# A change to a kernel

A Trainium2 kernel in raw Bass. Each change is traced through the code before it is run; then its result is given, and at the end why.

## The inputs

From the reference program:

~~~python
D_MODEL = 1024
BATCH = 1
SEQ = 1024
DEPTH = 1
DEC_BATCH = 8
DEC_SEQ = 8
PAST_LEN = 1024
PAGE_SIZE = 128
D_CONV = D_MODEL // 2
CONV_WIDTH = 3
N_HEADS = 8
HEAD_DIM = 64
D_ATT = N_HEADS * HEAD_DIM
D_FF = 4 * D_MODEL
Q_BLOCK = 128
RMS_EPS = 1e-6
SB_BIAS_INIT = -8.0
SPLIT_POINTS = (D_CONV, 2 * D_CONV, 3 * D_CONV,
                3 * D_CONV + D_ATT, 3 * D_CONV + 2 * D_ATT, 3 * D_CONV + 3 * D_ATT,
                3 * D_CONV + 3 * D_ATT + D_MODEL)
D_IN = 3 * D_CONV + 3 * D_ATT + 2 * D_MODEL
kernel_name = "hybrid_shortconv_stickbreaking_step"
_drawn_inputs = setup_inputs
def setup_inputs(seed: int = 0) -> dict:
    key = jax.random.key(seed)
    ks = jax.random.split(key, 20)
    n_pages = PAST_LEN // PAGE_SIZE
    n_used = DEC_BATCH * n_pages
    n_pool = n_used + n_used // 4
    f32 = jnp.float32
    x_prompt = jax.random.normal(ks[0], (BATCH, SEQ, D_MODEL), f32)
    x_sample = jax.random.normal(ks[1], (DEC_BATCH, DEC_SEQ, D_MODEL), f32)
    cache_k = jax.random.normal(ks[2], (DEPTH, n_pool, PAGE_SIZE, N_HEADS, HEAD_DIM), f32)
    cache_v = jax.random.normal(ks[3], (DEPTH, n_pool, PAGE_SIZE, N_HEADS, HEAD_DIM), f32)
    state_conv = jax.random.normal(ks[4], (DEPTH, DEC_BATCH, CONV_WIDTH - 1, D_CONV), f32)
    page_table = jax.random.permutation(ks[5], n_pool)[:n_used].astype(jnp.int32).reshape(DEC_BATCH, n_pages)
    norm1_w = 1.0 + 0.02 * jax.random.normal(ks[6], (DEPTH, D_MODEL), f32)
    w_in = jax.random.normal(ks[7], (DEPTH, D_MODEL, D_IN), f32) * D_MODEL ** -0.5
    conv_w = jax.random.normal(ks[8], (DEPTH, CONV_WIDTH, D_CONV), f32) * CONV_WIDTH ** -0.5
    w_proj_conv = jax.random.normal(ks[9], (DEPTH, D_CONV, D_MODEL), f32) * D_CONV ** -0.5
    w_proj_attn = jax.random.normal(ks[10], (DEPTH, D_ATT, D_MODEL), f32) * D_ATT ** -0.5
    att_bias = SB_BIAS_INIT + 0.1 * jax.random.normal(ks[16], (DEPTH, N_HEADS), f32)
    w_out = jax.random.normal(ks[11], (DEPTH, D_MODEL, D_MODEL), f32) * D_MODEL ** -0.5
    norm2_w = 1.0 + 0.02 * jax.random.normal(ks[12], (DEPTH, D_MODEL), f32)
    w_up = jax.random.normal(ks[13], (DEPTH, D_MODEL, D_FF), f32) * D_MODEL ** -0.5
    w_down = jax.random.normal(ks[14], (DEPTH, D_FF, D_MODEL), f32) * D_FF ** -0.5
    norm_f_w = 1.0 + 0.02 * jax.random.normal(ks[15], (D_MODEL,), f32)
    return {"x_prompt": x_prompt, "x_sample": x_sample, "cache_k": cache_k, "cache_v": cache_v,
            "state_conv": state_conv, "page_table": page_table, "norm1_w": norm1_w, "w_in": w_in,
            "conv_w": conv_w, "w_proj_conv": w_proj_conv, "w_proj_attn": w_proj_attn,
            "att_bias": att_bias, "w_out": w_out,
            "norm2_w": norm2_w, "w_up": w_up, "w_down": w_down, "norm_f_w": norm_f_w}
def setup_inputs(seed=0):
    import zlib
    import numpy as np
    out = dict(_drawn_inputs(seed))
    spreads = {}
    factors = {'cache_k': 5.94,
     'cache_v': 4.694,
     'w_proj_attn': 4.687,
     'att_bias': 8.0,
     'norm2_w': 3.39,
     'norm_f_w': 2.846}
    for name, (base, spread) in spreads.items():
        noise = np.random.default_rng([zlib.crc32(name.encode()), seed]).standard_normal(out[name].shape)
        drawn = base * np.exp(spread * noise) if base else spread * noise
        out[name] = __import__('jax').numpy.asarray(drawn.astype(out[name].dtype))
    for name, factor in factors.items():
        out[name] = (out[name] * factor).astype(out[name].dtype)
    return out
~~~

## The kernel

This version passes the check below. Parts that the changes do not touch are left out, as marked.

~~~python
from contextlib import ExitStack
import concourse.bass as bass
from concourse import mybir
F32 = mybir.dt.float32
F32R = mybir.dt.float32r
I32 = mybir.dt.int32
ALU = mybir.AluOpType
ACT = mybir.ActivationFunctionType
P = 128
EPS = 1e-6
Z_MAX = 40.0
MASKED = -1e30
Q, K, V, C, U, B = range(6)
GRAN = 4
N_CONST = 2
N_COLS_IN = 6
N_EARLY, N_STEPS = 5, 79
CONV_STEPS = 7
def ds(start, size):
    return bass.ds(start, size)
def hybrid_layer(nc, x_prompt, x_sample, cache_k, cache_v, state_conv, page_table, norm1_w, w_in, conv_w,
                 w_proj_conv, w_proj_attn, att_bias, w_out, norm2_w, w_up, w_down, norm_f_w,
                 y_prompt, y_sample, k_prompt, v_prompt, conv_prompt, k_sample, v_sample, conv_sample):
    _, SEQ, D = x_prompt.shape
    NSEQ, NEW, _ = x_sample.shape
    _, N_POOL, PAGE, NH, HD = cache_k.shape
    N_PAGES = page_table.shape[1]
    DC = state_conv.shape[3]
    D_FF = w_up.shape[2]
    SMP = NSEQ * NEW
    NTOK = SEQ + SMP
    KT = D // P
    NB = SEQ // P
    NPAIR = NH * HD // P
    PAST = N_PAGES * PAGE
    KEYS = PAST + SMP
    NQ = D_FF // D
    NITER = NSEQ // 2
    assert PAGE == P and 2 * HD == P and DC == NPAIR * P and NB == 8 and PAST == 8 * P and 2 * NEW * NSEQ == P
    CH = [(0, 364), (364, 728), (728, NTOK)]
    COL = {Q: 3 * DC, K: 3 * DC + D // 2, V: 3 * DC + D, C: DC, U: 2 * DC, B: 0}
    COL_GC, COL_GA = 3 * DC + 3 * NH * HD, 3 * DC + 3 * NH * HD + D
# ... lines 43 to 53 left out
    def rows(w):
        return w.rearrange("o (k p) n -> p (o k) n", p=P)
    win, wpc, wpa, wo, wup, wdn = map(rows, (w_in, w_proj_conv, w_proj_attn, w_out, w_up, w_down))
    ctx = ExitStack()
    with ctx:
        cursor = [(nc.sbuf_base + 31) // 32 * 32]
        def place(name, shape, dt, at=None):
            size = 4
            for n in shape[1:]:
                size *= n
            off = cursor[0] if at is None else at
            if at is None:
                cursor[0] += (size + 31) // 32 * 32
            return nc.alloc_sbuf_tensor_at(name, shape, dt, offset=off)
        ident = place("ident", [P, P], F32)
        identr = place("identr", [P, P], F32R)
        ones = place("ones", [P, P], F32)
        diag_cap = place("diag_cap", [P, P], F32)
        new_cap = place("new_cap", [P, NITER * SMP], F32)
        bias_p = place("bias_p", [P, NH], F32)
        bias_s = place("bias_s", [P, 1], F32)
        N_OLD = 2 * NSEQ
        N_END = 2 + 2 * NSEQ
        AT_CW = NPAIR * N_OLD
        AT_W2 = AT_CW + 3 * NPAIR
        N_COL = AT_W2 + KT
# ... lines 80 to 88 left out
        WIDE = KT * NTOK
# ... lines 90 to 104 left out
        CW = 364
# ... lines 106 to 108 left out
        CWB = -(-4 * CW // 32) * 32
        XIN = r4 + 4 * NTOK + CWB
# ... lines 111 to 115 left out
        NY = 3
# ... lines 117 to 121 left out
        ks = place("ks", [P, NPAIR * SMP], F32)
        vs = place("vs", [SMP, NPAIR * P], F32)
# ... lines 124 to 127 left out
        NV = 2 + SEQ + NSEQ * (2 + NEW)
        vcu = place("vcu", [P, NV], F32)
        NZ, NT = 4, 2
# ... lines 131 to 134 left out
        stage = [place(f"stage{s}", [P, GRAN * P], F32) for s in range(2)]
        otmp = place("otmp", [P, 2 * P], F32)
        ends = place("ends", [P, NPAIR * N_END], F32)
        assert cursor[0] <= nc.sbuf_usable_end, cursor[0] - nc.sbuf_usable_end
        cursor[0] = scratch
        cache = [place(f"cache{s}", [P, GRAN * NPAIR * P], F32) for s in range(4)]
        ROWS = NPAIR * 2 * NEW
        NWIN = 2 * NPAIR
        WIN = P + 2 * NEW
        qblk = place("qblk", [P, NWIN * WIN], F32)
        kct = [place(f"kct{s}", [P, NPAIR * 512], F32) for s in range(2)]
        zs_c = place("zs_c", [P, KEYS], F32)
        sp_s = place("sp_s", [P, KEYS], F32)
        swT = place("swT", [P, (N_PAGES + 1) * P], F32)
        so = [place(f"so{s}", [ROWS, NPAIR * P], F32) for s in range(2)]
        end_rows = place("end_rows", [NPAIR * N_END, P], F32)
        assert cursor[0] <= nc.sbuf_usable_end, cursor[0] - nc.sbuf_usable_end
        cursor[0] = r2
        xr = place("xr", [P, (NB + 1) * D], F32)
        sq0 = place("sq0", [P, D], F32)
        w1b = place("w1b", [P, D], F32)
        def f32(t):
            return t.bitcast(F32)
        def blocks(t, n=P):
            return t.rearrange("p (k n) -> p k n", n=n)
        ps = ctx.enter_context(nc.psum_tensor("ps", [P, 8 * 512], F32))
        X_BANK = [2 + 2 * (b % 3) for b in range(NB + 1)]
        def bank(b, a=0, e=512):
            return ps[:, b * 512 + a:b * 512 + e]
        ZB, TURN, AVB = 3, 5, 7
        credits = []
        def sem(name, credit=0):
            s = ctx.enter_context(nc.semaphore(name))
            if credit:
                credits.append((s, credit))
            return s
        consts_in = sem("consts_in")
        const_step = sem("const_step")
        w1_in, bias_in = sem("w1_in"), sem("bias_in")
# ... lines 174 to 198 left out
        ends_made, ends_turned, end_rows_made, ends_out = (sem(n) for n in ("ends_made", "ends_turned", "end_rows_made", "ends_out"))
        page_in = [sem(f"page_in{s}") for s in range(4)]
        page_used = sem("page_used", 4)
        qblk_zero, qblk_made = sem("qblk_zero"), sem("qblk_made")
        s_turned = sem("s_turned")
# ... lines 204 to 206 left out
        s_zc = sem("s_zc", 1)
        s_exp, s_sp, s_suffix, s_arg, s_w = (sem(n) for n in ("s_exp", "s_sp", "s_suffix", "s_arg", "s_w"))
        swt_made = sem("swt_made")
        so_full, so_copied, so_made = sem("so_full"), sem("so_copied"), sem("so_made", 2)
# ... lines 211 to 227 left out
        UNITS = 2 * NB
        UNIT = [(h, t) for top in range(NB - 1, 0, -2) for h in range(2) for t in (top, top - 1)]
        def width(u):
            return (UNIT[u][1] + 1) * P
        def groups(u):
            n = width(u) // P
            return [(a, min(a + GRAN, n)) for a in range(0, n, GRAN)]
        def has(u):
            return 0 <= u < UNITS
        def is_pair_end(u):
            return has(u) and u % 2 == 1
# ... lines 239 to 259 left out
        FIRST, LAST = 2, UNITS + 3
        TAIL = UNITS - 1
        N_LATE = 8
        AHEAD = 0.95
        def work(n):
            return 4 * P + sum(width(u) for u in (n + 1, n - 1, n - 2, n - 3) if has(u))
        def nothing():
            pass
# ... lines 268 to 272 left out
            def dense_step():
                order.append(("dense", i, *next(dense)))
# ... lines 275 to 309 left out
        TURNS = [e for e in order if e[0] in ("k_out", "v_out", "turn")]
        turn_no = {e: n for n, e in enumerate(TURNS)}
        W_TURNS = [e for e in order if e[0] == "turn"]
        w_no = {e: n for n, e in enumerate(W_TURNS)}
        AVS = [e for e in order if e[0] == "av"]
        av_no = {e: n for n, e in enumerate(AVS)}
        assert UNITS % NZ == 0
        def both_turned(u, j):
            return av_no[("av", u[0], u[1] | 1, j)]
        N_DENSE = 18
        P1_DENSE = NPAIR * N_DENSE
        def chunk_read(eng, i, k, c):
            if k in (V, C):
                eng.wait_ge(dense_copied, i * 6 + 3 * (k - V) + c + 1)
            else:
                eng.wait_ge(dense_free, i * 12 + 3 * (k if k < V else k - 2) + c + 1 + 3)
        def bank_free(eng, i, k, c):
            if k == Q:
                eng.wait_ge(dense_free, i * 12 + c + 1)
            else:
                chunk_read(eng, i, k - 1, c)
        S_TURNS = 4 * GRAN + 3 + 2
        K_TURNS = 4 * GRAN
        BY_DVE = [t < 4 or t % 2 == 1 for t in range(4 * GRAN)]
        DVE_PAGES = sum(BY_DVE)
        ACT_PAGES = 4 * GRAN - DVE_PAGES
        def kct_copied(eng, j, t):
            if BY_DVE[t]:
                eng.wait_ge(kct_dve, j * DVE_PAGES + sum(BY_DVE[:t + 1]) + 2)
            else:
                eng.wait_ge(kct_act, j * ACT_PAGES + t + 1 - sum(BY_DVE[:t + 1]) + 2)
        def key_use(j):
            return 0 if isinstance(j, int) and j == 0 else j * 2 - 1
        def value_use(j, last):
            return 2 * NITER - 1 if last else j * 2 + 2
        def newest_keys(j, last):
            return j if last else j + 1
        def out_use(j):
            return 0 if isinstance(j, int) and j == 0 else j - 1
        def turns_before(j):
            return 0 if isinstance(j, int) and j == 0 else S_TURNS - K_TURNS
        def s_weights_turned(j, last):
            return j * S_TURNS + (K_TURNS if last else 2 * K_TURNS)
# ... lines 353 to 365 left out
        def apart(eng):
            eng.sem_inc(passed, 1)
        def p1a_done(eng):
            eng.wait_ge(o_made, NPAIR * NB)
            eng.wait_ge(dense_free, 12 * NPAIR + 3)
            eng.wait_ge(turned_used, len(AVS))
            for s in range(2):
                eng.wait_ge(stage_out[s], 48 * NPAIR + 1)
        block = ctx.enter_context(nc.Block())
        @block.sync
        def _(sp_):
            def weight_tile(slot, views, wait):
                sp_.wait_ge(w_split, wait)
                apart(sp_)
                dst = blocks(raw[slot])
                for half, view in enumerate(views):
                    sp_.dma_start(dst[:, half * 4:half * 4 + 4, :], view).then_inc(raw_in[slot], 16)
            def halves(w, k0, col):
                return [w[:, k0 + 4 * s:k0 + 4 * s + 4, ds(col, P)] for s in range(2)]
            sp_.dma_start(w1b[:, :], norm1_w.to_broadcast([P, D])).then_inc(w1_in, 16)
            for b in range(0, NB, 2):
                sp_.dma_start(blocks(xr, D)[:, b:b + 2, :], xp[:, b:b + 2, :]).then_inc(x_in[b // 2], 16)
            sp_.dma_start(xr[0:SMP, NB * D:(NB + 1) * D], xs).then_inc(x_in[NB // 2], 16)
            def store_rows(i, tile, j):
                s = (3 * (tile == V) + j) % 2
                sp_.wait_ge(stage_made, i * 6 + 3 * (tile == V) + j + 1)
                apart(sp_)
                prompt, sample = kv_out[tile]
                if j < 2:
                    sp_.dma_start(prompt[:, j * GRAN:(j + 1) * GRAN, ds(i * P, P)], blocks(stage[s])).then_inc(stage_out[s], 16)
                else:
                    sp_.dma_start(sample[:, ds(i * P, P)], stage[s][0:SMP, 0:P]).then_inc(stage_out[s], 16)
            def win_tile(n):
                if n < 6 * NPAIR:
                    i, k = n // 6, n % 6
                    weight_tile(k % 2, halves(win, 0, i * P + COL[k]), n + 1)
# ... lines 402 to 407 left out
                    store_rows(e[1], K, e[2])
                if e[0] == "v_out":
                    store_rows(e[1], V, e[2])
            with nc.allow_non_contiguous_dma(reason="small constants"):
                for n in range(P // NEW):
                    sp_.dma_start(bias_s[n * NEW:(n + 1) * NEW, :],
                                  att_bias[:, n % NH:n % NH + 1].to_broadcast([NEW, 1])).then_inc(bias_in, 16)
            sp_.wait_ge(consts_in, 16 * N_CONST)
            sp_.wait_ge(z_full, NPAIR * UNITS)
            def page_groups(j, src, use, first=False):
                for g in range(4):
                    if first and g == 2:
                        p1a_done(sp_)
                    sp_.wait_ge(page_used, use * 4 + g + 1)
                    apart(sp_)
                    numbers = [sp_.value_load(pages[0:1, ds(j * (2 * N_PAGES) + g * GRAN + n, 1)]) for n in range(GRAN)]
                    for n, page in enumerate(numbers):
                        sp_.dma_start(cache[g][:, n * NPAIR * P:(n + 1) * NPAIR * P].rearrange("p (o n) -> p o n", o=1),
                                      src[ds(page, 1), :, :].rearrange("o p n -> p o n")).then_inc(page_in[g], 16)
            page_groups(0, ck, 0, True)
            with sp_.Fori(0, NITER - 1) as j:
# ... lines 429 to 468 left out
            for s in range(2):
                sp_.wait_ge(stage_out[s], 16 * 3 * NPAIR + 1)
            sp_.wait_ge(ends_out, 16 * 2 * NPAIR)
        @block.gpsimd
        def _(pool):
# ... lines 474 to 476 left out
            steps = [0]
            def step(ins):
                steps[0] += 1
                ins.then_inc(const_step, 1)
                pool.wait_ge(const_step, steps[0])
# ... lines 482 to 489 left out
            def split(t2, s, used):
                pool.wait_ge(raw_in[s], t2 * 32 + 32)
                if used is not None:
                    pool.wait_ge(*used)
                apart(pool)
                g.tensor_copy(wh[s][:, :], raw[s][:, :]).then_inc(w_hi, 1)
                return s
            def split_lo(s, t):
                pool.wait_ge(w_hi, t + 1)
                apart(pool)
                g.tensor_tensor(wl[s][:, :], raw[s][:, :], f32(wh[s][:, :]), ALU.subtract).then_inc(w_split, 1)
            for t in range(2):
                split(0, t, None)
                split_lo(t, t)
            for n in range(P // NEW):
                cap = ones[:, 0:NEW] if n == 0 else ones[:, NEW:2 * NEW]
                step(g.memset(cap, 0.0))
                step(g.affine_select(out=cap, in_=cap, compare_op=ALU.is_gt, fill=1.0, base=-NEW * n,
                                     pattern=[[-1, NEW]], channel_multiplier=1))
                step(g.affine_select(out=cap, in_=cap, compare_op=ALU.is_ge, fill=1.0, base=NEW - 1 + NEW * n,
                                     pattern=[[0, NEW]], channel_multiplier=-1))
                if n:
                    step(g.tensor_tensor(ones[:, 0:NEW], ones[:, 0:NEW], cap, ALU.mult))
            step(g.tensor_scalar(ones[:, 0:NEW], ones[:, 0:NEW], MASKED, Z_MAX, ALU.mult, ALU.add))
            step(g.memset(new_cap[:, :], MASKED))
            for j in range(NITER):
                for n in range(2):
                    at = j * SMP + (2 * j + n) * NEW
                    step(g.tensor_copy(new_cap[n * ROWS:(n + 1) * ROWS, at:at + NEW], ones[n * ROWS:(n + 1) * ROWS, 0:NEW]))
            step(g.memset(ones[:, :], 1.0))
            with g.Fori(1, 3 * NPAIR) as j:
                for s in range(2):
                    split(j, s, (dense_done, j * 6 + 3 * s - 6 + 3))
                    split_lo(s, j * 2 + s)
            T0 = 3 * NPAIR
# ... lines 525 to 527 left out
            def p2_tile(j, n, used):
                split(j * 3 + (T0 + n // 2), n % 2, used)
                split_lo(n % 2, j * 6 + (2 * T0 + n))
            def p2_rest(j):
                p2_tile(j, 2, (gate_done, j * 12 + 3))
                p2_tile(j, 3, (gate_done, j * 12 + 6))
                p2_tile(j, 4, (proj_done, j * 6 + 3))
                p2_tile(j, 5, (gate_done, j * 12 + 9))
# ... lines 536 to 550 left out
        def _(pe):
            mm, tr = nc.tensor.matmul, nc.tensor.transpose
            def product(out, w, lo_w, ks, mov_h, mov_l, cols, first=True, last=True):
                n = len(ks)
                for a, k in enumerate(ks):
                    x = slice(k * NTOK + cols[0], k * NTOK + cols[1])
                    for m, (lhs, rhs) in enumerate(((w, mov_h), (w, mov_l), (lo_w, mov_h))):
                        ins = mm(out, lhs[:, k * P:(k + 1) * P], rhs[:, x], start=(first and a == 0 and m == 0),
                                 stop=(last and a == n - 1 and m == 2))
                return ins
            def width_of(c):
                return CH[c][1] - CH[c][0]
# ... lines 563 to 576 left out
            def turn_bank(e):
                n = turn_no[e]
                if n >= 2:
                    was = TURNS[n - 2]
                    if was[0] == "turn":
                        pe.wait_ge(tl_made, w_no[was] + 1)
                    else:
                        pe.wait_ge(stage_made, was[1] * 6 + 3 * (was[0] == "v_out") + was[2] + 1)
                return TURN + n % 2
# ... lines 586 to 658 left out
            def keys(j):
                for g in range(4):
                    n, half = g // 2, g % 2
                    pe.wait_ge(page_in[g], key_use(j) * 64 + 64)
                    for a in range(GRAN):
# ... lines 664 to 666 left out
                        else:
                            pe.wait_ge(so_made, out_use(j) * 2 + t + 1)
                        b = TURN + t % 2
                        for p in range(NPAIR):
                            ins = tr(bank(b, p * P, (p + 1) * P), cache[g][:, (a * NPAIR + p) * P:(a * NPAIR + p + 1) * P], ident[:, :])
                        ins.then_inc(s_turned, 1)
                        if g and a % 2:
                            logits(j, g - 1, a // 2)
                pe.wait_ge(new_z_read, j + 1)
                apart(pe)
                for w in range(NWIN):
                    if w == NWIN - 1:
                        logits(j, 3, 0)
                        logits(j, 3, 1)
                    p = w % NPAIR
                    ins = mm(bank(AVB, 0, SMP), qblk[:, w * P:(w + 1) * P], ks[:, p * SMP:(p + 1) * SMP],
                             start=(w == 0), stop=(w == NWIN - 1))
                ins.then_inc(new_z_full, 1)
            def logits(j, g, part):
                n, half = g // 2, g % 2
                if part == 0:
                    for engine in (True, False):
                        pages_of = [t for t in range(g * GRAN, (g + 1) * GRAN) if BY_DVE[t] == engine]
                        if pages_of:
                            kct_copied(pe, j, pages_of[-1])
                    if g == 0:
                        pe.wait_ge(s_zc, j + 1)
                        pe.wait_ge(qblk_made, j * 4 + 4)
                for p in range(2 * part, 2 * part + 2):
                    w = n * NPAIR + p
                    ins = mm(bank(ZB + half), qblk[:, w * P:(w + 1) * P], kct[g % 2][:, p * 512:(p + 1) * 512],
                             start=(w == 0), stop=(w == NWIN - 1))
                if part:
                    ins.then_inc(page_used, 1)
            def values(j, last):
                def turn_weights(t):
                    if t < 2:
                        kct_copied(pe, newest_keys(j, last), 4 * GRAN - 2 + t)
                    else:
                        pe.wait_ge(swt_made, j * 3 + 1)
                    apart(pe)
                    for b in range(GRAN * t, min(GRAN * (t + 1), N_PAGES + 1)):
                        m = P if b < N_PAGES else SMP
                        ins = tr(ps[0:m, (TURN + t % 2) * 512 + (b % GRAN) * P:(TURN + t % 2) * 512 + (b % GRAN) * P + P],
                                 zs_c[:, b * P:b * P + m], ident[:, :])
                    ins.then_inc(s_turned, 1)
                def page_sums(n, half):
                    g = 2 * n + half
                    if n == 0:
                        pe.wait_ge(swt_made, j * 3 + half + 1)
                    pe.wait_ge(page_in[g], value_use(j, last) * 64 + 64)
                    for a in range(GRAN):
                        at = (half * GRAN + a) * P + n * ROWS
                        ins = mm(ps[0:ROWS, n * 512:(n + 1) * 512], swT[:, at:at + ROWS],
                                 cache[g][:, a * NPAIR * P:(a + 1) * NPAIR * P], start=(half == 0 and a == 0), stop=False)
                    ins.then_inc(page_used, 1)
                def new_sum(n):
                    if n == 0:
                        pe.wait_ge(swt_made, j * 3 + 3)
                        apart(pe)
                    at = N_PAGES * P + n * ROWS
                    mm(ps[0:ROWS, n * 512:(n + 1) * 512], swT[0:SMP, at:at + ROWS], vs[:, :], start=False, stop=True).then_inc(so_full, 1)
                def turn_outputs(n):
                    pe.wait_ge(so_copied, j * 2 + n + 1)
                    apart(pe)
                    for p in range(NPAIR):
                        ins = tr(bank(TURN + n, p * ROWS, (p + 1) * ROWS), so[n][:, p * P:(p + 1) * P], ident[0:ROWS, 0:ROWS])
                    ins.then_inc(s_turned, 1)
                pe.wait_ge(s_w, j + 1)
                apart(pe)
                turn_weights(0)
                turn_weights(1)
                page_sums(0, 0)
                turn_weights(2)
                page_sums(0, 1)
                new_sum(0)
                page_sums(1, 0)
                turn_outputs(0)
                page_sums(1, 1)
                new_sum(1)
                turn_outputs(1)
            p1a_done(pe)
            pe.wait_ge(ends_made, 2 * NPAIR)
            tr(ps[0:NPAIR * N_END, 2 * 512:2 * 512 + P], ends[:, :], ident[:, :]).then_inc(ends_turned, 1)
            pe.wait_ge(ks_made, NPAIR)
            pe.wait_ge(v_made, 3 * NPAIR)
# ... lines 753 to 759 left out
            with pe.Fori(0, KT // 2) as j:
                for h in range(2):
                    for k in range(2):
                        n = 3 * h + k
                        pe.wait_ge(w_split, j * 6 + base + n + 1)
                        for c in range(3):
                            d = 6 * h + 3 * k + c
# ... lines 767 to 779 left out
            def plain_tile(slot, tile_no, first_step, mov_h, mov_l, ready=None):
                pe.wait_ge(w_split, tile_no)
                for c in range(3):
                    pe.wait_ge(step_free, first_step + c + 1)
                    if ready is not None:
                        pe.wait_ge(ready[0], ready[1] + c)
                    product(bank(3 * slot + c, 0, width_of(c)), wh[slot], wl[slot], range(KT), mov_h, mov_l, CH[c]).then_inc(step_done, 1)
            with pe.Fori(0, KT // 2) as j:
                for h in range(2):
                    def turn_x(g):
                        n = 3 * h + g
                        pe.wait_ge(xt_free, j * 6 + n + 1)
                        apart(pe)
                        for b in range(GRAN * g, min(GRAN * g + GRAN, NB + 1)):
                            m = P if b < NB else SMP
                            ins = tr(bank(6 + n % 2, (b % GRAN) * P, (b % GRAN) * P + m), xin[0:m, b * P:(b + 1) * P], ident[0:m, 0:m])
                        ins.then_inc(xt_turned, 1)
# ... lines 797 to 837 left out
        def _(act):
            A = nc.scalar.activation
# ... lines 840 to 847 left out
            def root(b):
                n, r = (P if b < NB else SMP), stat[b]
                act.wait_ge(x_in[b // 2], 16)
                if b == 0:
                    act.wait_ge(const_step, N_EARLY)
                else:
                    act.wait_ge(x_squared, b)
                A(sq0[0:n, :], xr[0:n, b * D:(b + 1) * D], ACT.Square, accum_out=r[0:n, 0:1]).then_inc(x_squared, 1)
                act.wait_ge(x_squared, b + 1)
                A(r[0:n, 1:2], r[0:n, 0:1], ACT.Sqrt, scale=1.0 / D, bias=eps[0:n, 0:1]).then_inc(x_root, 1)
# ... lines 858 to 887 left out
            for e in order:
# ... lines 889 to 913 left out
                elif e[0] == "turn":
# ... lines 915 to 921 left out
                    A(blocks(th[n % NT], 2 * P)[:, 0:z - a, x:x + P], blocks(bank(TURN + turn_no[e] % 2, 0, (z - a) * P)),
                      ACT.Copy).then_inc(th_made, 1)
                elif e[0] == "out":
                    _, i, u = e
# ... lines 926 to 929 left out
                    r, o = slice(h * HD, h * HD + HD), slice(HD - h * HD, 2 * HD - h * HD)
                    A(otmp[r, :], ps[o, AVB * 512:AVB * 512 + 2 * P], ACT.Copy).then_inc(otmp_made, 1)
            def keys(j, between=()):
                copy_keys(act, j, between, False, kct_act, lambda out, in_: A(out, in_, ACT.Copy))
            def softplus(j):
                act.wait_ge(s_zc, j + 1 + 1)
                A(sp_s[:, :], zs_c[:, :], ACT.Exp).then_inc(s_exp, 1)
                act.wait_ge(s_exp, j + 1)
                A(sp_s[:, :], sp_s[:, :], ACT.Ln, bias=1.0).then_inc(s_sp, 1)
            def weights(j):
                act.wait_ge(s_arg, j + 1)
                A(zs_c[:, :], zs_c[:, :], ACT.Exp).then_inc(s_w, 1)
            def values(j, last):
                for t in range(3):
                    n = P if t < 2 else SMP
                    w = 512 if t < 2 else P
                    act.wait_ge(s_turned, s_weights_turned(j, last) + t + 1)
                    A(swT[0:n, t * 512:t * 512 + w], ps[0:n, (TURN + t % 2) * 512:(TURN + t % 2) * 512 + w], ACT.Copy).then_inc(swt_made, 1)
                for n in range(2):
                    act.wait_ge(so_full, j * 2 + n + 1)
                    A(so[n][:, :], ps[0:ROWS, n * 512:(n + 1) * 512], ACT.Copy).then_inc(so_copied, 1)
            p1a_done(act)
            act.wait_ge(ends_turned, 1)
            A(end_rows[:, :], ps[0:NPAIR * N_END, 2 * 512:2 * 512 + P], ACT.Copy).then_inc(end_rows_made, 1)
            act.wait_ge(end_rows_made, 1)
            for i in range(NPAIR):
                new, own = AT_CW + i * 2, i * N_OLD
                act.dma_start(cp[:, i * P:(i + 1) * P], end_rows[new:new + 2, :]).then_inc(ends_out, 16)
                act.dma_start(cs[:, i * P:(i + 1) * P], end_rows[own:own + N_OLD, :]).then_inc(ends_out, 16)
            keys(0)
            with act.Fori(0, NITER - 1) as j:
                keys(j + 1, ((4, softplus), (7, weights)))
                values(j, False)
            softplus(NITER - 1)
            weights(NITER - 1)
            values(NITER - 1, True)
            act.wait_ge(so_made, 2 * NITER + 2)
            for k in range(KT):
                A(bh[:, k * NTOK:(k + 1) * NTOK], br[:, k * NTOK:(k + 1) * NTOK], ACT.Copy).then_inc(b_hi, 1)
            act.wait_ge(ends_out, 16 * 2 * NPAIR)
            with act.Fori(0, KT // 2) as j:
                for h in range(2):
                    for k in range(2):
                        for c in range(3):
                            d = 6 * h + 3 * k + c
                            act.wait_ge(gate_done, j * 12 + d + 1)
# ... lines 976 to 978 left out
            for c in range(3):
                (a, z) = CH[c]
                act.wait_ge(m_made, 3 * KT - 3 + c + 1 + 3)
                for k in (slice(0, KT // 2), slice(KT // 2, KT)):
                    A(blocks(mh, NTOK)[:, k, a:z], blocks(mg, NTOK)[:, k, a:z], ACT.Copy).then_inc(m_hi, 1)
            act.wait_ge(m_lo, 6)
            with act.Fori(0, KT // 2) as j:
                for h in range(2):
                    f = j * 2 + h
                    for g in range(3):
# ... lines 989 to 991 left out
                        apart(act)
                        A(x1[:, ds(f * NTOK + g * 512, w)], bank(6 + n % 2, 0, w), ACT.Copy).then_inc(xt_free, 1)
                    for c in range(3):
                        n, (a, z) = 3 * h + c, CH[c]
                        act.wait_ge(step_free, j * 6 + n + 1 + 6)
                        apart(act)
                        A(yh[:, ds(f * NTOK + a, z - a)], x1[:, ds(f * NTOK + a, z - a)], ACT.Copy, scale=w2c[:, ds(f, 1)]).then_inc(y_hi, 1)
                        act.wait_ge(ssq_made, j * 6 + n + 1)
                        apart(act)
# ... lines 1001 to 1027 left out
        def _(v):
            V_ = nc.vector
            v.wait_ge(const_step, N_EARLY)
            V_.tensor_copy(identr[:, :], ident[:, :]).then_inc(identr_made, 1)
            def scale_rows(b):
                n, r = (P if b < NB else SMP), stat[b]
                v.wait_ge(x_root, b + 1)
                V_.reciprocal(r[0:n, 2:3], r[0:n, 1:2]).then_inc(x_rec, 1)
                v.wait_ge(x_rec, b + 1)
                V_.scalar_tensor_tensor(out=xr[0:n, b * D:(b + 1) * D], in0=xr[0:n, b * D:(b + 1) * D], scalar=r[0:n, 2:3],
                                        in1=w1b[0:n, :], op0=ALU.mult, op1=ALU.mult).then_inc(x_scaled, 1)
# ... lines 1039 to 1049 left out
            SB = 2 + SEQ
# ... lines 1051 to 1108 left out
            for e in order:
# ... lines 1110 to 1125 left out
                elif e[0] == "suffix":
                    u = e[2]
                    W = width(u)
# ... lines 1129 to 1142 left out
                elif e[0] == "v_out":
# ... lines 1144 to 1146 left out
                    if e[2] < 2:
                        src = stage[s][:, :].rearrange("p (b h d) -> p b h d", h=2, d=HD)
                        dst = vhl[:, e[2] * GRAN * 2 * P:(e[2] + 1) * GRAN * 2 * P].rearrange("p (b h x d) -> p b h x d", h=2, x=2, d=HD)
                        for h in range(2):
                            V_.tensor_copy(dst[:, :, h, h, :], src[:, :, h, :]).then_inc(vh_made, 1)
                        v.wait_ge(vh_made, i * 4 + 2 * e[2] + 2)
                        V_.tensor_tensor(dst[:, :, 0, 1, :], src[:, :, 0, :], f32(dst[:, :, 0, 0, :]), ALU.subtract)
                        V_.tensor_tensor(dst[:, :, 1, 0, :], src[:, :, 1, :], f32(dst[:, :, 1, 1, :]), ALU.subtract).then_inc(v_made, 1)
                    else:
                        V_.tensor_copy(vs[:, ds(i * P, P)], stage[s][0:SMP, 0:P]).then_inc(v_made, 1)
                elif e[0] == "out":
                    u = e[2]
# ... lines 1159 to 1161 left out
                    V_.tensor_tensor(br[r, ds(i * NTOK + (4 * NTOK + t // 2 * (2 * P)), 2 * P)], ps[r, AVB * 512:AVB * 512 + 2 * P],
                                     otmp[r, :], ALU.add).then_inc(o_made, 1)
            evac(NPAIR - 1, N_DENSE - 1)
            def own_q(j):
                for n in range(2):
                    for h in range(2):
                        r = slice(h * HD, h * HD + HD)
                        dst = qblk[r, n * NPAIR * WIN:(n + 1) * NPAIR * WIN].rearrange("p (w x) -> p w x", x=WIN)[:, :, h * NEW:h * NEW + NEW]
                        src = qs[r, :].rearrange("p (w x) -> p w x", x=SMP)[:, :, ds(j * (2 * NEW) + n * NEW, NEW)]
                        V_.tensor_copy(dst, src).then_inc(qblk_made, 1)
            def capped(j):
                v.wait_ge(new_z_full, j + 1)
                V_.scalar_tensor_tensor(out=zs_c[:, PAST:KEYS], in0=bank(AVB, 0, SMP), scalar=bias_s[:, 0:1],
                                        in1=new_cap[:, ds(j * SMP, SMP)], op0=ALU.add, op1=ALU.min).then_inc(new_z_read, 1)
                V_.tensor_scalar(zs_c[:, 0:PAST], ps[:, ZB * 512:ZB * 512 + PAST], bias_s[:, 0:1], Z_MAX,
                                 ALU.add, ALU.min).then_inc(s_zc, 1)
            def keys(j, between=()):
                copy_keys(v, j, between, True, kct_dve, lambda out, in_: V_.tensor_copy(out, in_))
            def suffix(j):
                rev = sp_s[:, :][:, ::-1]
                v.wait_ge(s_sp, j + 1)
                V_.tensor_tensor_scan(rev, rev, rev, 0.0, ALU.add, ALU.bypass).then_inc(s_suffix, 1)
                v.wait_ge(s_suffix, j + 1)
                V_.tensor_tensor(zs_c[:, :], zs_c[:, :], sp_s[:, :], ALU.subtract).then_inc(s_arg, 1)
            def values(j, last):
                for n in range(2):
                    v.wait_ge(s_turned, s_weights_turned(j, last) + 3 + n + 1)
                    for h in range(2):
                        r = slice(h * HD, h * HD + HD)
                        step_ = ROWS + 2 * NEW
                        src = ps[r, (TURN + n) * 512:(TURN + n) * 512 + NPAIR * step_].rearrange("p (w x) -> p w x", x=step_)[:, :, h * NEW:h * NEW + NEW]
                        dst = blocks(br[r, :], NTOK)[:, NPAIR:2 * NPAIR, ds(j * (2 * NEW) + (SEQ + n * NEW), NEW)]
                        ins = V_.tensor_copy(dst, src)
                    ins.then_inc(so_made, 1)
            p1a_done(v)
            v.wait_ge(bias_in, 16 * (P // NEW))
            v.wait_ge(const_step, N_STEPS)
            V_.memset(qblk[:, :], 0.0).then_inc(qblk_zero, 1)
            v.wait_ge(qblk_zero, 1)
            v.wait_ge(qs_made, NPAIR)
# ... lines 1202 to 1216 left out
            with v.Fori(0, KT // 2) as j:
                for h in range(2):
                    for c in range(3):
# ... lines 1220 to 1223 left out
                        v.wait_ge(gate_free, j * 12 + 6 * h + c + 3 + 1 + 2)
                        V_.tensor_tensor(m, bank(2 + 2 * (d % 2), 0, w), sgc[:, a:z], ALU.mult).then_inc(gated_c, 1)
                        V_.tensor_tensor(sga[:, a:z], bank(3 + 2 * (d % 2), 0, w), sga[:, a:z], ALU.mult).then_inc(gated_a, 1)
                        v.wait_ge(gated_c, j * 6 + d + 1)
# ... lines 1228 to 1260 left out
                    def low(n):
                        a, z = CH[n % 3]
                        y = ds((j * 2 + n // 3) * NTOK + a, z - a)
                        v.wait_ge(h_hi, g * (3 * KT) + j * 6 + n + 1)
                        V_.tensor_tensor(hl[:, y], ts_[n % 2][:, 0:z - a], f32(hh[:, y]), ALU.subtract).then_inc(h_lo, 1)
# ... lines 1266 to 1289 left out
INPUTS = ["x_prompt", "x_sample", "cache_k", "cache_v", "state_conv", "page_table", "norm1_w", "w_in", "conv_w",
          "w_proj_conv", "w_proj_attn", "att_bias", "w_out", "norm2_w", "w_up", "w_down", "norm_f_w"]
def kernel(**inputs):
# ... lines 1293 to 1303 left out
    for name in INPUTS:
        a = np.ascontiguousarray(inputs[name])
        arrays["in_" + name] = a
        args.append(nc.dram_tensor("in_" + name, a.shape, mybir.dt.from_np(a.dtype), kind="ExternalInput").ap())
    for name, shape in shapes:
        args.append(nc.dram_tensor("out_" + name, shape, F32, kind="ExternalOutput").ap())
# ... lines 1310 to 1313 left out
~~~

## The check

Each version is built for the chip and then run in the instruction-level simulator with its race detector on. The run must end, and the outputs must be finite and agree with the reference within bounds. A version can fail by a data race, a semaphore race, a deadlock, NaN or inf, wrong values, a read of memory that it has not written, or a refusal by the build. The simulator fills memory that was never written with NaN and refuses most reads of bytes that still belong to an earlier tile. The race detector takes semaphore waits and drains, with what follows from them, as order. Queue order serves between TensorE's matmuls and transposes, except in the row-tile case below; on another engine it does not order a compute instruction's write after an earlier compute instruction's read, whatever the distance. It also counts as data races, when nothing orders them, two engines on one PSUM bank and 32-partition quadrant, reads included; two matmuls from different row tiles of one tiling mode into one bank and quadrant; and two Pool instructions in which different Q7 cores both read or both write the same 16 partitions, the cores being counted from each operand's start partition. A wait on an engine's compute instruction covers its earlier compute instructions. Most reads of SBUF or PSUM bytes last written under another tensor's name are refused, padding included.

## Change 1, to the kernel above

~~~diff
--- before.py
+++ after.py
@@ -138,15 +138,13 @@
         assert cursor[0] <= nc.sbuf_usable_end, cursor[0] - nc.sbuf_usable_end
         cursor[0] = scratch
         cache = [place(f"cache{s}", [P, GRAN * NPAIR * P], F32) for s in range(4)]
-        ROWS = NPAIR * 2 * NEW
-        NWIN = 2 * NPAIR
-        WIN = P + 2 * NEW
-        qblk = place("qblk", [P, NWIN * WIN], F32)
+        TILE = 4 * NEW
+        qblk = place("qblk", [P, 2 * NPAIR * TILE], F32)
         kct = [place(f"kct{s}", [P, NPAIR * 512], F32) for s in range(2)]
         zs_c = place("zs_c", [P, KEYS], F32)
         sp_s = place("sp_s", [P, KEYS], F32)
         swT = place("swT", [P, (N_PAGES + 1) * P], F32)
-        so = [place(f"so{s}", [ROWS, NPAIR * P], F32) for s in range(2)]
+        so = [place(f"so{s}", [P, P], F32) for s in range(2)]
         end_rows = place("end_rows", [NPAIR * N_END, P], F32)
         assert cursor[0] <= nc.sbuf_usable_end, cursor[0] - nc.sbuf_usable_end
         cursor[0] = r2
@@ -411,7 +409,7 @@
             with nc.allow_non_contiguous_dma(reason="small constants"):
                 for n in range(P // NEW):
                     sp_.dma_start(bias_s[n * NEW:(n + 1) * NEW, :],
-                                  att_bias[:, n % NH:n % NH + 1].to_broadcast([NEW, 1])).then_inc(bias_in, 16)
+                                  att_bias[:, n // 4 * 2 + n % 2:n // 4 * 2 + n % 2 + 1].to_broadcast([NEW, 1])).then_inc(bias_in, 16)
             sp_.wait_ge(consts_in, 16 * N_CONST)
             sp_.wait_ge(z_full, NPAIR * UNITS)
             def page_groups(j, src, use, first=False):
@@ -501,21 +499,24 @@
             for t in range(2):
                 split(0, t, None)
                 split_lo(t, t)
-            for n in range(P // NEW):
-                cap = ones[:, 0:NEW] if n == 0 else ones[:, NEW:2 * NEW]
+            def cap_of(n):
+                return ones[:, n * NEW:(n + 1) * NEW]
+            for m in range(P // NEW):
+                n = m // 2 % 2
+                cap = cap_of(n) if m in (0, 2) else cap_of(2)
                 step(g.memset(cap, 0.0))
-                step(g.affine_select(out=cap, in_=cap, compare_op=ALU.is_gt, fill=1.0, base=-NEW * n,
+                step(g.affine_select(out=cap, in_=cap, compare_op=ALU.is_gt, fill=1.0, base=-NEW * m,
                                      pattern=[[-1, NEW]], channel_multiplier=1))
-                step(g.affine_select(out=cap, in_=cap, compare_op=ALU.is_ge, fill=1.0, base=NEW - 1 + NEW * n,
+                step(g.affine_select(out=cap, in_=cap, compare_op=ALU.is_ge, fill=1.0, base=NEW - 1 + NEW * m,
                                      pattern=[[0, NEW]], channel_multiplier=-1))
-                if n:
-                    step(g.tensor_tensor(ones[:, 0:NEW], ones[:, 0:NEW], cap, ALU.mult))
-            step(g.tensor_scalar(ones[:, 0:NEW], ones[:, 0:NEW], MASKED, Z_MAX, ALU.mult, ALU.add))
+                if m not in (0, 2):
+                    step(g.tensor_tensor(cap_of(n), cap_of(n), cap, ALU.mult))
+            step(g.tensor_scalar(ones[:, 0:2 * NEW], ones[:, 0:2 * NEW], MASKED, Z_MAX, ALU.mult, ALU.add))
             step(g.memset(new_cap[:, :], MASKED))
             for j in range(NITER):
                 for n in range(2):
                     at = j * SMP + (2 * j + n) * NEW
-                    step(g.tensor_copy(new_cap[n * ROWS:(n + 1) * ROWS, at:at + NEW], ones[n * ROWS:(n + 1) * ROWS, 0:NEW]))
+                    step(g.tensor_copy(new_cap[:, at:at + NEW], cap_of(n)))
             step(g.memset(ones[:, :], 1.0))
             with g.Fori(1, 3 * NPAIR) as j:
                 for s in range(2):
@@ -670,34 +671,32 @@
                         for p in range(NPAIR):
                             ins = tr(bank(b, p * P, (p + 1) * P), cache[g][:, (a * NPAIR + p) * P:(a * NPAIR + p + 1) * P], ident[:, :])
                         ins.then_inc(s_turned, 1)
-                        if g and a % 2:
-                            logits(j, g - 1, a // 2)
+                        if g and a == 1:
+                            logits(j, g - 1)
                 pe.wait_ge(new_z_read, j + 1)
                 apart(pe)
-                for w in range(NWIN):
-                    if w == NWIN - 1:
-                        logits(j, 3, 0)
-                        logits(j, 3, 1)
-                    p = w % NPAIR
-                    ins = mm(bank(AVB, 0, SMP), qblk[:, w * P:(w + 1) * P], ks[:, p * SMP:(p + 1) * SMP],
-                             start=(w == 0), stop=(w == NWIN - 1))
+                for n in range(2):
+                    if n:
+                        logits(j, 3)
+                    for p in range(NPAIR):
+                        ins = mm(ps[p * TILE:(p + 1) * TILE, AVB * 512:AVB * 512 + SMP], own_queries(n, p), ks[:, p * SMP:(p + 1) * SMP],
+                                 start=(n == 0), stop=(n == 1))
                 ins.then_inc(new_z_full, 1)
-            def logits(j, g, part):
+            def own_queries(n, p):
+                return qblk[:, (n * NPAIR + p) * TILE:(n * NPAIR + p + 1) * TILE]
+            def logits(j, g):
                 n, half = g // 2, g % 2
-                if part == 0:
-                    for engine in (True, False):
-                        pages_of = [t for t in range(g * GRAN, (g + 1) * GRAN) if BY_DVE[t] == engine]
-                        if pages_of:
-                            kct_copied(pe, j, pages_of[-1])
-                    if g == 0:
-                        pe.wait_ge(s_zc, j + 1)
-                        pe.wait_ge(qblk_made, j * 4 + 4)
-                for p in range(2 * part, 2 * part + 2):
-                    w = n * NPAIR + p
-                    ins = mm(bank(ZB + half), qblk[:, w * P:(w + 1) * P], kct[g % 2][:, p * 512:(p + 1) * 512],
-                             start=(w == 0), stop=(w == NWIN - 1))
-                if part:
-                    ins.then_inc(page_used, 1)
+                for engine in (True, False):
+                    pages_of = [t for t in range(g * GRAN, (g + 1) * GRAN) if BY_DVE[t] == engine]
+                    if pages_of:
+                        kct_copied(pe, j, pages_of[-1])
+                if g == 0:
+                    pe.wait_ge(s_zc, j + 1)
+                    pe.wait_ge(qblk_made, j * 4 + 4)
+                for p in range(NPAIR):
+                    ins = mm(ps[p * TILE:(p + 1) * TILE, (ZB + half) * 512:(ZB + half + 1) * 512], own_queries(n, p),
+                             kct[g % 2][:, p * 512:(p + 1) * 512], start=(n == 0), stop=(n == 1))
+                ins.then_inc(page_used, 1)
             def values(j, last):
                 def turn_weights(t):
                     if t < 2:
@@ -716,22 +715,24 @@
                         pe.wait_ge(swt_made, j * 3 + half + 1)
                     pe.wait_ge(page_in[g], value_use(j, last) * 64 + 64)
                     for a in range(GRAN):
-                        at = (half * GRAN + a) * P + n * ROWS
-                        ins = mm(ps[0:ROWS, n * 512:(n + 1) * 512], swT[:, at:at + ROWS],
-                                 cache[g][:, a * NPAIR * P:(a + 1) * NPAIR * P], start=(half == 0 and a == 0), stop=False)
+                        for p in range(NPAIR):
+                            at = (half * GRAN + a) * P + p * TILE
+                            ins = mm(ps[p * TILE:(p + 1) * TILE, n * 512:n * 512 + P], swT[:, at:at + TILE],
+                                     cache[g][:, (a * NPAIR + p) * P:(a * NPAIR + p + 1) * P], start=(half == 0 and a == 0), stop=False)
                     ins.then_inc(page_used, 1)
                 def new_sum(n):
                     if n == 0:
                         pe.wait_ge(swt_made, j * 3 + 3)
                         apart(pe)
-                    at = N_PAGES * P + n * ROWS
-                    mm(ps[0:ROWS, n * 512:(n + 1) * 512], swT[0:SMP, at:at + ROWS], vs[:, :], start=False, stop=True).then_inc(so_full, 1)
+                    for p in range(NPAIR):
+                        at = N_PAGES * P + p * TILE
+                        ins = mm(ps[p * TILE:(p + 1) * TILE, n * 512:n * 512 + P], swT[0:SMP, at:at + TILE], vs[:, p * P:(p + 1) * P],
+                                 start=False, stop=True)
+                    ins.then_inc(so_full, 1)
                 def turn_outputs(n):
                     pe.wait_ge(so_copied, j * 2 + n + 1)
                     apart(pe)
-                    for p in range(NPAIR):
-                        ins = tr(bank(TURN + n, p * ROWS, (p + 1) * ROWS), so[n][:, p * P:(p + 1) * P], ident[0:ROWS, 0:ROWS])
-                    ins.then_inc(s_turned, 1)
+                    tr(bank(TURN + n, 0, P), so[n][:, :], ident[:, :]).then_inc(s_turned, 1)
                 pe.wait_ge(s_w, j + 1)
                 apart(pe)
                 turn_weights(0)
@@ -947,7 +948,7 @@
                     A(swT[0:n, t * 512:t * 512 + w], ps[0:n, (TURN + t % 2) * 512:(TURN + t % 2) * 512 + w], ACT.Copy).then_inc(swt_made, 1)
                 for n in range(2):
                     act.wait_ge(so_full, j * 2 + n + 1)
-                    A(so[n][:, :], ps[0:ROWS, n * 512:(n + 1) * 512], ACT.Copy).then_inc(so_copied, 1)
+                    A(so[n][:, :], ps[:, n * 512:n * 512 + P], ACT.Copy).then_inc(so_copied, 1)
             p1a_done(act)
             act.wait_ge(ends_turned, 1)
             A(end_rows[:, :], ps[0:NPAIR * N_END, 2 * 512:2 * 512 + P], ACT.Copy).then_inc(end_rows_made, 1)
@@ -1166,7 +1167,8 @@
                 for n in range(2):
                     for h in range(2):
                         r = slice(h * HD, h * HD + HD)
-                        dst = qblk[r, n * NPAIR * WIN:(n + 1) * NPAIR * WIN].rearrange("p (w x) -> p w x", x=WIN)[:, :, h * NEW:h * NEW + NEW]
+                        own = n * 2 * NEW + h * NEW
+                        dst = qblk[r, n * NPAIR * TILE:(n + 1) * NPAIR * TILE].rearrange("p (w x) -> p w x", x=TILE)[:, :, own:own + NEW]
                         src = qs[r, :].rearrange("p (w x) -> p w x", x=SMP)[:, :, ds(j * (2 * NEW) + n * NEW, NEW)]
                         V_.tensor_copy(dst, src).then_inc(qblk_made, 1)
             def capped(j):
@@ -1188,8 +1190,8 @@
                     v.wait_ge(s_turned, s_weights_turned(j, last) + 3 + n + 1)
                     for h in range(2):
                         r = slice(h * HD, h * HD + HD)
-                        step_ = ROWS + 2 * NEW
-                        src = ps[r, (TURN + n) * 512:(TURN + n) * 512 + NPAIR * step_].rearrange("p (w x) -> p w x", x=step_)[:, :, h * NEW:h * NEW + NEW]
+                        own = n * 2 * NEW + h * NEW
+                        src = ps[r, (TURN + n) * 512:(TURN + n) * 512 + P].rearrange("p (w x) -> p w x", x=TILE)[:, :, own:own + NEW]
                         dst = blocks(br[r, :], NTOK)[:, NPAIR:2 * NPAIR, ds(j * (2 * NEW) + (SEQ + n * NEW), NEW)]
                         ins = V_.tensor_copy(dst, src)
                     ins.then_inc(so_made, 1)
~~~

### Trace

1. Inventory of the diff, in order.
   - Placement: `ROWS`, `NWIN`, `WIN` go and `TILE = 4 * NEW` = 32 comes. `qblk` shrinks from 8·144 to 8·32 words, and `so` goes from [64, 512] to [128, 128].
   - Sync: `bias_s` takes head `n // 4 * 2 + n % 2`.
   - Pool: the cap loop builds two caps in `ones` columns 0:16 with scratch 16:24. `new_cap` copies span all partitions. The semaphore is `const_step`.
   - PE `keys`/`logits`: 32-column matmuls into quadrant p of banks 3, 4 and 7. `logits` is no longer split in two, and the semaphore is `page_used`.
   - PE `page_sums`, `new_sum`, `turn_outputs`: banks 0, 1 and 5, 6, with `so_full` and `s_turned`.
   - ACT copies `so`. DVE `own_q` and `values` use new column offsets.

2. Space and names. `qblk` loses 3584 bytes per partition, and the two `so` tiles lose 1536 bytes each. `cache` and `qblk` keep their starts. `kct`, `zs_c`, `sp_s`, `swT`, `so` and `end_rows` move down. PE, ACT and DVE each call `p1a_done` before their first use of this part, and each moved tile has a printed writer or one in the omitted `copy_keys`. No growth means no space question.

3. Row order. A row is now p·32 + n·16 + h·8 + q. For 8-row group m this gives p = m // 4, n = m // 2 % 2 and h = m % 2. The bias head is 2p + h = `n // 4 * 2 + n % 2` in the loop's own variable: group 0 gives 0, group 5 gives 3, group 15 gives 7. The cap loop uses `n = m // 2 % 2`, which agrees.

4. Cap values. Could a `new_cap` copy over all 128 rows admit the wrong sequence? Each factor is 1 outside block m, and `cap_of(n)` multiplies only blocks of that n. Rows of the other sequence therefore hold 1, and `MASKED, Z_MAX, ALU.mult, ALU.add` makes them about -1e30. The first caps, m = 0 and m = 2, are built in place in columns 0:8 and 8:16. Later factors use 16:24, and every step waits for its own `const_step`. The values are consistent.

5. Does the number of Pool steps still meet `N_EARLY, N_STEPS = 5, 79`? P // NEW = 16 and NITER = 4.
   - Before: 16·3 = 48 fills and selects, plus `if n:` multiplies for n = 1..15, which is 15. That is 63. The `tensor_scalar`, the `new_cap` memset, 8 copies and the final `ones` memset add 11, giving 74. With the 5 early steps the total is 79, exactly the constant.
   - After: 48 again. `if m not in (0, 2)` runs for 14 values of m, because both m = 0 and m = 2 are skipped. That is 62, plus the same 11, giving 73. With 5 early steps the total is 78.
   No hunk touches the constant line.

6. Who waits for 79, and can anything else raise the count? DVE runs `v.wait_ge(const_step, N_STEPS)` after `p1a_done(v)`. `const_step = sem("const_step")` has no credit, so it starts at 0. The printed increment is `ins.then_inc(const_step, 1)` inside `step`, one per call, and `step` waits at `steps[0]`, which self-adjusts to 78. The early steps are in left-out lines, but 5 + 74 = 79 fits the old code exactly and the diff alters no line of that region. The wait is left one short.

7. Consequence, followed engine by engine.
   - DVE stops before `V_.memset(qblk[:, :], 0.0)`, so `own_q` never raises `qblk_made`.
   - PE reaches `logits(0, 0)` during group 1. Even if the page copies that DVE should make were available, `pe.wait_ge(qblk_made, j * 4 + 4)` asks for 4 and nothing comes.
   - ACT `softplus` asks `s_zc` for 2 with one credit and one increment due from `capped` on DVE, which is not reached.
   - SP's page loads stop on `page_used`: the four credits cover the first use of each slot, and the later ones need PE.
   - Pool's later weight splitting cannot supply the missing increment, since the printed steps all precede its `Fori`.
   Every engine that could move DVE is itself waiting or has no step left.

8. Remaining places: logits. Four matmuls write 32 partitions each, at 0, 32, 64 and 96, into one bank. `start=(n == 0)` clears only that quadrant; the Trainium skill's PSUM page gives the zero region as bank × quadrants written, so groups p = 0..3 do not clear each other. All use K = 128, so they differ in column tiles, not row tiles. `kct_copied` still precedes all four matmuls, and the inc on the last follows the others in TensorE order. `page_used` still rises 4 per `keys` and 4 per `values`, 8 per j.

9. Own-sequence rows. In `own_q`, sequence n fills columns n·16 + h·8 of its tile, and the rest stays zero from the memset. Matmuls for n = 0 and n = 1 into one quadrant thus add onto zero rows of the other sequence. The new-key bank starts at n == 0 and stops at n == 1 for each p, with `logits(j, 3)` between in other banks.

10. Sums and turn. `page_sums(0, 0)`, a = 0, p = 1 takes `swT` columns 32:64 and head pair 1 of `cache[0]`, into ps[32:64, 0:128] with start. The last writer, `new_sum`, uses vs[:, p·128:(p+1)·128] and stop. ACT reads all 128 partitions of 128 columns after `so_full`, all written. One 128×128 transpose puts row p·32 + n·16 + h·8 + q in that column, and the DVE view with x = 32 picks [64, 4, 8], matching `dst`. The `s_turned` count stays 16 + 3 + 2 = 21 per j.

11. Bank reuse across j: `page_sums` of j + 1 waits for `swt_made`, whose ACT copy comes after ACT's `so` copies of j, so that wait covers them. No race appears here.

12. Weighing. The new layout, flags and counts hold in every place traced. The one fault is the count: 78 steps against a wait for 79. It depends on no schedule and is met the first time DVE leaves phase one. A check of the step total in left-out lines would turn this into a build stop, but none is printed. The forecast is a hang on `const_step`.

Verdict before the run: it deadlocks (chance of passing: 4 in 100).

### Result

The version deadlocked.

~~~text
DeadlockException: Deadlock detected!
simulate(): machine quiescent with 24 timeline(s) still parked — deadlock:
  core 0 I-1602: parked on SemWait { wait: SyncWait { sync_type: semaphore, id: 105, ant_name: Some("raw_in0"), wait_mode: sem_ge_imm, wait_value: Some(416), wait_reg: None }, receive_overhead_ns: 8 }
  core 0 I-468: parked on SemWait { wait: SyncWait { sync_type: semaphore, id: 159, ant_name: Some("page_used"), wait_mode: sem_ge_reg, wait_value: None, wait_reg: Some("SP_tmp_465") }, receive_overhead_ns: 0 }
  core 0 I-5140: parked on SemWait { wait: SyncWait { sync_type: semaphore, id: 164, ant_name: Some("kct_dve"), wait_mode: sem_ge_imm, wait_value: Some(3), wait_reg: None }, receive_overhead_ns: 29 }
  core 0 I-7889: parked on SemWait { wait: SyncWait { sync_type: semaphore, id: 162, ant_name: Some("s_turned"), wait_mode: sem_ge_imm, wait_value: Some(5), wait_reg: None }, receive_overhead_ns: 8 }
[cut]
~~~

## Trying a fix

Steps 5 to 7 found this fault: `step` now raises `const_step` 5 + 73 = 78 times, while DVE waits for `N_STEPS`, still 79. The cut message shows the consequences: PE likely at `kct_dve` 3, ACT likely at `s_turned` 5, SP at `page_used`. A repair can supply the recounted constant.

~~~diff
--- before.py
+++ after.py
@@ -15,5 +15,5 @@
 N_CONST = 2
 N_COLS_IN = 6
-N_EARLY, N_STEPS = 5, 79
+N_EARLY, N_STEPS = 5, 78
 CONV_STEPS = 7
 def ds(start, size):
~~~

The wait becomes 5 early steps plus 48 fills and selects, 14 multiplies and 11 others, which is 78. It still covers the last `ones` memset, so DVE reaches `qblk` with every cap written. No space or other count moves. The risk is a second fault in the row layout that the stop hid, in `copy_keys` or another left-out line; the printed row order, quadrant flags and page counts agree, so it weighs little. Chance of passing: 91 in 100.

The patched version failed with a data race.

~~~text
RaceCondition: Single-core race (core 0)
WRITE(bl_77) without proper synchronization with prior op READ(end_rows_130) that updates ends_out to 16, but this WRITE only waited on ends_out >= 0. The prior op is SDMA packets on HWDGE queue of Activation (qActDynamicHW) engines 0,1 (#8 on engine 0).
Prior Instruction I-7879 : ACT DMACopy wait:S[end_rows_made]>=1 out=[dt.float32@out_conv_prompt_set:[[512, 2], [1, 128]]] in=[dt.float32@end_rows_130_set+8192:[[128, 2], [1, 128]]] queue=qActDynamicHW mode=Copy oob_is_err=True cce_op=AluOpType.bypass single_packet=False ant_dge_precooked=True  update:S[ends_out]+=16
Current Instruction I-9692 : DVE TensorTensor wait:S[b_hi]>=8 out=[dt.float32r@bl_77_set+7616:[[8704, 128], [1, 1088]]] in=[dt.float32@br_72_set+7616:[[8704, 128], [1, 1088]], dt.float32@bh_76_set+7616:[[8704, 128], [1, 1088]]] op=AluOpType.subtract  update:S[b_lo]++1
~~~

### A second try, on top of the first

The first fault is gone: the run passed the `const_step` wait and now shows one that it hid. Step 2 moved `end_rows` down by 3584 + 2 · 1536 = 6656 bytes and saw no space question. The message has ACT's conv DMA reading `end_rows` while DVE writes the last piece of `bl`, from 7616 = 7 · 1088, after `b_hi` >= 8 only. The smaller `qblk` and `so` tiles let the two names share bytes. ACT does wait for `ends_out` 16 · 2 · 4 = 128, but after the eight `bh` copies that raise `b_hi`, so DVE's wait carries no order after the DMAs. Putting that wait before the first copy is a repair; every count of `b_hi` then implies it. Padding would restore only the old address, and DVE's own `bl` lines are left out.

~~~diff
--- before.py
+++ after.py
@@ -966,7 +966,7 @@
             values(NITER - 1, True)
             act.wait_ge(so_made, 2 * NITER + 2)
+            act.wait_ge(ends_out, 16 * 2 * NPAIR)
             for k in range(KT):
                 A(bh[:, k * NTOK:(k + 1) * NTOK], br[:, k * NTOK:(k + 1) * NTOK], ACT.Copy).then_inc(b_hi, 1)
-            act.wait_ge(ends_out, 16 * 2 * NPAIR)
             with act.Fori(0, KT // 2) as j:
                 for h in range(2):
~~~

The eight DMAs give `ends_out` its full 128 and depend on nothing after `end_rows_made`, so the earlier wait cannot deadlock. DVE's wait on `b_hi` then follows those reads, as do likely all later writers of that place. No count or address changes. The other moved tiles are read only by compute engines, and `so_made` covers those reads before `bh` is copied. A further overlap or a value fault in a later phase remains possible. Chance of passing: 89 in 100.

The patched version passed the check.

The run confirms both hunks together, and not on a chip; the first alone had ended in the race. The patch cures both faults and keeps the row layout. It also orders the eight `bh` copies after the conv DMAs, though the message names only a `bl` write. Padding before `end_rows` is another place to mend. That all later writers follow `b_hi` remains a guess at left-out lines.

## Why change 1 failed

A wait above the sum of all increments never ends; this comes from the code. Before the change 15 multiplies made the total exactly `N_STEPS`. A chip would hang too: the Trainium skill's page on hangs lists unsatisfiable semaphore waits as a cause.

The second rule: a compute engine's write over bytes that a DMA reads must be ordered after that DMA's completion. A wait on an engine's compute instruction covers the engine's earlier compute instructions and what it had waited for by then, but not a DMA that it had only issued. Before the change the higher address of `end_rows` likely kept it clear of what was written before ACT's late wait.

The trace in hindsight. The forecast of a deadlock was right. Steps 5 and 6 decided it, and 48 + 14 + 11 + 5 = 78 recounts correctly; the 5 early steps rest on left-out lines, and the runs bear the total out. The cut message does not print DVE's wait on `const_step`; that the run got past the stop with only the constant changed shows it.

Step 7 is false in place: "PE reaches `logits(0, 0)` during group 1". The message has a wait for `kct_dve` at 3, likely PE's for page 0's copy, whereas `logits(0, 0)` would ask `kct_dve` for 4 + 2 = 6. PE stopped before it, and ACT, likely the engine waiting for `s_turned` at 5, before `softplus`.

Step 2's "No growth means no space question" does not follow: a smaller tile moves its successors onto bytes with other users. Step 12's "The one fault is the count" is false as well: with the count alone mended, the run ended in the race between the DMA out of `end_rows` and the write of `bl`. The patched version orders the two.

To carry over. When a change alters a loop that raises a semaphore once per instruction, recount all increments before and after, and compare the total with every constant that another engine waits for. When it shrinks a tile, check who later writes the bytes that the tiles behind it now take, DMA reads included.
